# Transformer encoder block with two attention branches and sixteen routed experts

A Trainium2 kernel in raw Bass, and a series of changes to it. Each change is traced through the code, then its result is given.

A common list of steps drives the compute engines through modulation, attention, output projection, routing and top-k. After it, every engine runs a loop over the experts, of 15 trips on sync and 16 on the others. In that loop gpsimd gathers token rows into `xeS` and `xeP` by indirect DMA, the tensor engine transposes them and runs the gate, up and down matmuls, the scalar and vector engines evacuate PSUM, and gpsimd scatter-adds `yeS` and `yeP` into `acc_d`. The sync engine streams twelve weight chunks per expert through six `ring` slots. Semaphore counts that are linear in `e` order the engines; on gpsimd, `gate` writes `spare` and counts `gated` after each group of waits.

## The inputs

The reference program's inputs, by name, type and shape:

~~~text
x_prompt: float32 [1, 256, 1024]
x_sample: float32 [1, 1024, 1024]
c_prompt: float32 [1, 1024]
c_sample: float32 [1, 1024]
w_ada: float32 [1, 1024, 6144]
b_ada: float32 [1, 6144]
norm1_g: float32 [1, 1024]
w_in: float32 [1, 1024, 3584]
q_norm_g: float32 [1, 64]
k_norm_g: float32 [1, 64]
sink: float32 [1, 8]
w_branch_a: float32 [1, 512, 1024]
w_branch_b: float32 [1, 512, 1024]
w_out: float32 [1, 1024, 1024]
norm2_g: float32 [1, 1024]
w_router: float32 [1, 1024, 16]
w_e_gate: float32 [1, 16, 1024, 2048]
w_e_up: float32 [1, 16, 1024, 2048]
w_e_down: float32 [1, 16, 2048, 1024]
rel_bias: float32 [32, 8]
norm_f_g: float32 [1024]
~~~

## The kernel

This version passes the check below. Parts that the changes do not touch are left out, as marked.

~~~python
from contextlib import ExitStack
import numpy as np
import concourse.bass as bass
from concourse import mybir
F32 = mybir.dt.float32
U32 = mybir.dt.uint32
ALU = mybir.AluOpType
ACT = mybir.ActivationFunctionType
AX = mybir.AxisListType
P = 128
D = 1024
KD = D // P
SEQ, DEC = 256, 1024
TOK = SEQ + DEC
NT = TOK // P
PT_TILES = SEQ // P
HD = 64
NPAIR = 4
QKV = 1536
WIN = 128
N_BUCKETS, MAX_DISTANCE = 32, 128
GRID_W, THETA = 64, 10000.0
NE = 16
CAP_S, CAP_P = 2 * DEC // NE, 2 * SEQ // NE
SLOTS = CAP_S + CAP_P
FF = 2048
KF = FF // P
EPS = 1e-6
NEG = -1e30
RELW = 511
CH = 4096
def rope_tables():
    t = np.arange(DEC)
    inv = (THETA ** (-np.arange(0, 32, 2, dtype=np.float32) / np.float32(32))).astype(np.float32)
    row = (t // GRID_W).astype(np.float32)[:, None] * inv
    col = (t % GRID_W).astype(np.float32)[:, None] * inv
    c = np.concatenate([np.cos(row), np.cos(row), np.cos(col), np.cos(col)], 1).astype(np.float32)
    s = np.concatenate([-np.sin(row), np.sin(row), -np.sin(col), np.sin(col)], 1).astype(np.float32)
    return tuple(np.ascontiguousarray(x.reshape(8, P, HD).transpose(1, 0, 2)) for x in (c, s))
# ... lines 40 to 52 left out
def group_of(t):
    return 0 if t < PT_TILES else 1
def attention_items():
    items = []
    for br in (0, 1):
        for lo, hi in ((0, PT_TILES), (PT_TILES, NT)):
            for qt in range(lo, hi):
                kts = list(range(lo, hi)) if br == 0 else list(range(max(lo, qt - 1), min(hi, qt + 2)))
                items += [(br, j, qt, kts) for j in range(NPAIR)]
    return items
# ... lines 63 to 105 left out
def t_jobs(step, items):
# ... lines 107 to 113 left out
    if k == "T":
        return [(step, (hh, a)) for hh in range(2) for a in range(0, len(items[step[1]][3]), 4)]
    if k == "I":
        return [(step, n) for n in range(4)]
    return []
def encoder(nc, x_p, x_s, c_p, c_s, w_ada, b_ada, n1g, w_in, qg, kg, sink, w_ba, w_bb, w_out, n2g, w_router,
            w_gate, w_up, w_down, rel_bias, nfg, rope_c, rope_s, onehot, y_p, y_s):
    items = attention_items()
    NI = len(items)
# ... lines 123 to 131 left out
    acc_d = [nc.dram_tensor("acc_prompt", [SEQ, D], F32).ap(), nc.dram_tensor("acc_sample", [DEC, D], F32).ap()]
    xn_d = [nc.dram_tensor("xn_prompt", [SEQ, D], F32).ap(), nc.dram_tensor("xn_sample", [DEC, D], F32).ap()]
    brow_d = nc.dram_tensor("bias_rows", [P * 8 * RELW + 8], F32)
    def token_rows(d, t):
        g = group_of(t)
        r = (t - (PT_TILES if g else 0)) * P
        return d[g][r:r + P, :]
    with ExitStack() as ctx:
        def sb(name, shape, dt=F32):
            return ctx.enter_context(nc.sbuf_tensor(name, shape, dt))
        def sem(name):
            return ctx.enter_context(nc.semaphore(name))
        arena = sb("arena", [P, 50688])
        def at(o, *dims):
            n = int(np.prod(dims))
            v = arena[:, o:o + n]
            if len(dims) == 2:
                v = v.rearrange("p (a b) -> p a b", a=dims[0])
            if len(dims) == 3:
                v = v.rearrange("p (a b c) -> p a b c", a=dims[0], b=dims[1])
            if len(dims) == 4:
                v = v.rearrange("p (a b c d) -> p a b c d", a=dims[0], b=dims[1], c=dims[2])
            return v
        hT = at(0, KD, TOK)
        qT = at(10240, 2, NPAIR, TOK)
        kz = at(20480, 2, 2, TOK)
        V = at(25600, 2, NT, P)
# ... lines 159 to 176 left out
        PT = at(R4 + 4096, 2, 8, P)
# ... lines 178 to 187 left out
        xn2 = at(24576, 2, D)
        h2T = [at(26624, KD, P), at(46592, KD, P)]
        affS = at(47616, DEC)[0:NE]
        ring = [0, 4096, 8192, 12288, 16384, R3]
        B = R3 + CH
        hidT = at(B, KF, SLOTS)
        xeT = at(B + 2560, KD, SLOTS)
        yeT = at(B + 3840, KD, SLOTS)
        xeS, xeP = at(B + 5120, D), at(B + 6144, D)[0:CAP_P]
        yeS, yeP = at(B + 7168, D), at(B + 8192, D)[0:CAP_P]
        gt2b = at(B + 9216, 2, D)
        sil = at(B + 11264, 2, SLOTS)
        nfb = at(B + 12288, D)
        fin = at(0, NT, D)
        finy = at(10240, NT, D)
        ident = sb("ident", [P, P])
        ones = sb("ones", [P, P])
        vec = sb("vec", [80, P])
        spare = sb("spare", [P, 1])
        vecT = sb("vecT", [P, 80])
        modT = sb("modT", [P, 48, 2])
        A1 = sb("A1", [P, KD, 2])
        A2 = sb("A2", [P, KD, 2])
        cS = sb("cS", [P, KD, 32])
        sel = sb("sel", [P, 2])
        wr = sb("wr", [P, KD, NE])
        gains = sb("gains", [P, 2, HD])
        snk = sb("snk", [P, 8])
        nsnk = sb("nsnk", [P, 8])
        relc = sb("relc", [32, 8])
        st = sb("st", [P, 2, 2, 8])
        rs = sb("rs", [P, 2, 8])
        qs = sb("qs", [P, 5, 10])
        affP = sb("affP", [NE, SEQ])
        lg = sb("lg", [P, 2, NE])
        af = sb("af", [P, 2, NE])
        rst = sb("rst", [P, 2, 4])
# ... lines 225 to 231 left out
        ps = ctx.enter_context(nc.psum_tensor("ps", [P, 8, 512], F32))
# ... lines 233 to 259 left out
        a2_ready, dg_ready, gt_ready = sem("a2_ready"), sem("dg_ready"), sem("gt_ready")
        mw_in, wo_in = [sem("mw_in0"), sem("mw_in1")], [sem("wo_in0"), sem("wo_in1")]
        m_done, sig_ready, mm_ready, merged_ready = sem("m_done"), sem("sig_ready"), sem("mm_ready"), sem("merged_ready")
        out_done, out_free = sem("out_done"), sem("out_free")
        xo_in = [sem("xo_in0"), sem("xo_in1")]
        x1_ready, xn2_ready = sem("x1_ready"), sem("xn2_ready")
        x1_out, xn2_out = [sem("x1_out0"), sem("x1_out1")], [sem("xn2_out0"), sem("xn2_out1")]
        h2_ready, r_done, rmax, rexp, aff_ready, affT_ready = (sem("h2_ready"), sem("r_done"), sem("rmax"), sem("rexp"),
                                                               sem("aff_ready"), sem("affT_ready"))
        topk_ready, idx_ready = sem("topk_ready"), sem("idx_ready")
        w_ld = [sem(f"w_ld{n}") for n in range(6)]
        nf_in = sem("nf_in")
        cidx = sem("cidx")
        gat = [sem("gat_p"), sem("gat_s")]
        sca = [sem("sca_p"), sem("sca_s")]
        xe_done, xe_ready = sem("xe_done"), sem("xe_ready")
        gu_done, sil_done, hid_done = sem("gu_done"), sem("sil_done"), sem("hid_done")
        dn_done, yT_done = sem("dn_done"), sem("yT_done")
        yt_done, ye_done, gated = sem("yt_done"), sem("ye_done"), sem("gated")
        experts_done = sem("experts_done")
        f_in = [sem(f"f_in{n}") for n in range(NT)]
        f_ss, f_v, f_sq, y_ready, y_out = sem("f_ss"), sem("f_v"), sem("f_sq"), sem("y_ready"), sem("y_out")
        def bank_of(n):
            return 5 + n % 3
        order = {s: n for n, s in enumerate(steps)}
        before = lambda kind, s: sum(1 for x in steps[:order[s]] if x[0] == kind)
        n_exp = lambda i, hh: 2 * i + hh + 1
        n_add = lambda i, hh: 2 * sum(1 for x in items[:i] if x[0] == 1) + hh + 1
        last_v_pt = [sum(-(-len(x[3]) // 4) for x in items[:i + 1]) for i in range(NI)]
        block = ctx.enter_context(nc.Block())
        @block.sync
        def _(sp):
            rows = [(0, 8, c_p[0].rearrange("(r p) -> r p", p=P)), (8, 8, c_s[0].rearrange("(r p) -> r p", p=P)),
                    (16, 48, b_ada[0].rearrange("(r p) -> r p", p=P)),
                    (64, 8, n1g[0].rearrange("(r p) -> r p", p=P)), (72, 8, n2g[0].rearrange("(r p) -> r p", p=P))]
            for r, n, src in rows:
                sp.dma_start(vec[r:r + n, :], src).then_inc(small_in, 16)
            sp.dma_start(relc[:], rel_bias).then_inc(small_in, 16)
            sp.dma_start(oneh, onehot).then_inc(small_in, 16)
            for t in range(2):
                sp.dma_start(xt[:, t], token_rows(x_d, t)).then_inc(x_in[t], 16)
            for c in range(4):
                sp.dma_start(at(ada_slot[c], KD, 512), ada_v[:, :, c * 512:(c + 1) * 512]).then_inc(ada_in[c], 16)
            sp.dma_start(gains[:, 0], qg[0].partition_broadcast(P)).then_inc(table_in, 16)
            sp.dma_start(gains[:, 1], kg[0].partition_broadcast(P)).then_inc(table_in, 16)
            sp.dma_start(snk[:], sink[0].partition_broadcast(P)).then_inc(table_in, 16)
            sp.dma_start(tabs[:, 0], rope_c).then_inc(table_in, 16)
            sp.dma_start(tabs[:, 1], rope_s).then_inc(table_in, 16)
# ... lines 308 to 348 left out
            def chunk_src(e, c):
                if c < 8:
                    w = (w_gate, w_up)[c % 2]
                    return w[0, e].rearrange("(k p) n -> p k n", p=P)[:, :, (c // 2) * 512:(c // 2 + 1) * 512]
                return w_down[0, e].rearrange("(k p) n -> p k n", p=P)[:, :, (c - 8) * 256:(c - 7) * 256]
            def load_chunk(e, c):
                s = c % 6
                dst = at(ring[s], KD, 512) if c < 8 else at(ring[s], KF, 256)
                sp.dma_start(dst, chunk_src(e, c)).then_inc(w_ld[s], 16)
            for t in range(2):
                sp.dma_start(xo[:, t], token_rows(x_d, t)).then_inc(xo_in[t], 16)
            for t in range(NT):
                if t + 2 < NT:
                    sp.wait_ge(x1_ready, t + 1)
                    sp.dma_start(xo[:, t % 2], token_rows(x_d, t + 2)).then_inc(xo_in[t % 2], 16)
                if t < 5:
                    load_chunk(0, t)
            sp.wait_ge(out_done, NT)
            load_chunk(0, 5)
            sp.wait_ge(gt_ready, 8)
            sp.dma_start(nfb, nfg.partition_broadcast(P)).then_inc(nf_in, 16)
            def used(e, c):
                return (gu_done, 16 * e + 4 * (c // 2) + 4) if c < 8 else (dn_done, 8 * e + 2 * (c - 8) + 2)
            with sp.Fori(0, NE - 1) as e:
                for s in (0, 3, 5):
                    sp.wait_ge(*used(e, s))
                    load_chunk(e, 6 + s)
                    load_chunk(e, 6 + (s ^ 1))
                for s in (0, 2, 3, 4, 5):
                    sp.wait_ge(*used(e, 6 + s))
                    load_chunk(e + 1, s)
                    if s == 0:
                        load_chunk(e + 1, 1)
            for s in range(6):
                sp.wait_ge(*used(NE - 1, s))
                load_chunk(NE - 1, 6 + s)
            sp.wait_ge(dn_done, 8 * NE)
            sp.wait_ge(sca[0], 16 * NE)
            sp.wait_ge(sca[1], 16 * NE)
            for t in range(NT):
                sp.dma_start(fin[:, t], token_rows(acc_d, t)).then_inc(f_in[t], 16)
            for t in range(NT):
                sp.wait_ge(y_ready, t + 1)
                sp.dma_start(token_rows(y_d, t), finy[:, t]).then_inc(y_out, 16)
            sp.wait_ge(y_out, 16 * NT)
        @block.gpsimd
        def _(gp):
            gp.memset(ident[:], 0.0).then_inc(const, 1)
            gp.memset(sel[:], 0.0).then_inc(const, 1)
            gp.memset(ones[:], 1.0).then_inc(const, 1)
            gp.memset(cS[:], 0.0).then_inc(const, 1)
            gp.wait_ge(const, 4)
            gp.affine_select(out=ident[:], in_=ident[:], compare_op=ALU.not_equal, fill=1.0, base=0,
# ... lines 402 to 408 left out
            for s in steps:
# ... lines 410 to 414 left out
                if k == "R":
                    i = s[1]
                    w = len(items[i][3]) * P
                    for hh in range(2):
                        gp.wait_ge(rinv_ready, 2 * i + hh + 1)
                        p_ = Pb[:, i % 2, hh, 0:w]
                        gp.tensor_scalar(p_, p_, st[:, i % 2, hh, 3:4], None, ALU.mult).then_inc(pn_ready, 1)
                if k == "M":
                    n = (s[1] * 3 + s[2])
                    w = 256 if s[2] == 2 else 512
                    gp.wait_ge(mm_ready, n + 1)
                    gp.tensor_tensor(merged[:, s[1], s[2] * 512:s[2] * 512 + w], sig[:, n % 2, 0, 0:w],
                                     sig[:, n % 2, 1, 0:w], ALU.add).then_inc(merged_ready, 1)
                if k in ("XO",):
                    t = s[1]
                    gp.wait_ge(xn2_ready, t + 1)
                    gp.dma_start(token_rows(xn_d, t), xn2[:, t % 2]).then_inc(xn2_out[t % 2], 16)
                    gp.dma_start(token_rows(acc_d, t), x1[:, t % 2]).then_inc(x1_out[t % 2], 16)
            def gather(e_idx):
                for b, dst in ((1, xeS), (0, xeP)):
                    gp.indirect_dma_start(out=dst, out_offset=None, in_=xn_d[b],
                                          in_offset=bass.IndirectOffsetOnAxis(ap=gidx[b][:, 0:1], axis=0))\
                        .then_inc(gat[b], 16)
            def gate(n=None):
                if n is not None:
                    gp.wait_ge(gated, n)
                gp.tensor_tensor(spare[:, 0:1], ones[:, 0:1], ones[:, 1:2], ALU.add).then_inc(gated, 1)
            for b in range(2):
                gp.wait_ge(xn2_out[b], 16 * (NT // 2))
                gp.wait_ge(x1_out[b], 16 * (NT // 2))
            gp.wait_ge(idx_ready, 4)
            for b in range(2):
                gp.tensor_copy(gidx[b][:], idx[b][:, 0:1]).then_inc(cidx, 1)
            gp.wait_ge(cidx, 2)
            gather(0)
            gate()
            with gp.Fori(0, NE) as e:
                for b in range(2):
                    gp.wait_ge(gat[b], 16 * e + 16)
                gp.wait_ge(xe_done, 3 * e + 3)
                gate(4 * e + 1)
                for b in range(2):
                    gp.tensor_copy(gidx[b][:], idx[b][:, bass.ds(e + 1, 1)]).then_inc(cidx, 1)
                    gp.tensor_copy(sidx[b][:], idx[b][:, bass.ds(e, 1)]).then_inc(cidx, 1)
                gp.wait_ge(cidx, 4 * e + 6)
                gate(4 * e + 2)
                gather(e)
                gp.wait_ge(ye_done, 4 * e + 5)
                gate(4 * e + 3)
                for b, src in ((1, yeS), (0, yeP)):
                    gp.indirect_dma_start(out=acc_d[b], out_offset=bass.IndirectOffsetOnAxis(ap=sidx[b][:, 0:1], axis=0),
                                          in_=src, in_offset=None, compute_op=ALU.add).then_inc(sca[b], 16)
                gp.wait_ge(sca[0], 16 * e + 16)
                gp.wait_ge(sca[1], 16 * e + 16)
                gate(4 * e + 4)
            gp.wait_ge(gat[0], 16 * NE + 16)
            gp.wait_ge(gat[1], 16 * NE + 16)
        @block.scalar
        def _(ac):
            def job(s, n=0):
                j = job_at[(s, n)]
                ac.wait_ge(t_done, j + 1)
                return ps[:, bank_of(j)], t_free[j % 3]
            for s in steps:
                k = s[0]
                if k == "vec":
                    b, free = job(s)
                    ac.wait_ge(const, 4)
                    ac.activation(cS[:, :, 0:2].rearrange("p k g -> p g k"),
                                  b[:, 0:16].rearrange("p (g k) -> p g k", g=2), ACT.Silu).then_inc(cs_ready, 1)
                    ac.activation(vecT[:], b[:, 0:80], ACT.Copy).then_inc(free, 1)
                if k == "br":
                    b, free = job(s)
                    ac.activation(brow[:, s[1], :], b[:, 0:RELW], ACT.Copy).then_inc(brow_ready, 1)
                if k == "AR":
                    c = s[1]
                    b, free = job(s)
                    if c >= 2:
                        ac.wait_ge(t_done, job_at[(("AC", c - 2), 0)] + 1)
                    ac.activation((modrow0 if c < 4 else modrow1)[:, c % 2], b, ACT.Copy).then_inc(modrow_ready, 1)
                if k == "XP":
                    t = s[1]
# ... lines 497 to 502 left out
                if k == "G":
# ... lines 504 to 507 left out
                    for c in range(3):
# ... lines 509 to 511 left out
                        if c:
                            v0 = 128 if c == 1 else 384
                            if t == 0:
                                ac.wait_ge(kz_zero, 1)
# ... lines 516 to 518 left out
                        elif c == 1:
                            ac.activation(raw[:, 512:640], b[:, 0:P], ACT.Copy)
                            ins = ac.activation(rawB[:, :, 0, :], b[:, 256:512].rearrange("p (j d) -> p j d", j=NPAIR),
                                                ACT.Copy)
                        else:
                            ac.activation(rawB[:, :, 1, :], b[:, 0:256].rearrange("p (j d) -> p j d", j=NPAIR), ACT.Copy)
                            ins = ac.activation(raw[:, 1280:1408], b[:, 256:384], ACT.Copy)
# ... lines 526 to 530 left out
                if k == "Q":
                    t = s[1]
                    for br in range(2):
                        b, free = job(s, br)
                        ac.activation(qT[:, br, :, t * P:(t + 1) * P], b.rearrange("p (j q) -> p j q", j=NPAIR),
                                      ACT.Copy, scale=1.0 if br == 0 else HD ** -0.5).then_inc(free, 1)
                if k == "S":
                    i = s[1]
                    br, j, qt, kts = items[i]
                    w = len(kts) * P
                    for hh in range(2):
                        h = j + 4 * hh
                        ac.wait_ge(nm_ready, 2 * i + hh + 1)
                        p_ = Pb[:, i % 2, hh, 0:w]
                        src = p_ if br else ps[:, 2 * hh:2 * hh + 2].rearrange("p a b -> p (a b)")[:, 0:w]
                        ac.activation(p_, src, ACT.Exp, bias=st[:, i % 2, hh, 0:1],
                                      accum_out=st[:, i % 2, hh, 1:2]).then_inc(e_done, 1)
                        if br:
                            ac.activation(st[:, i % 2, hh, 2:3], snk[:, h:h + 1], ACT.Exp,
                                          bias=st[:, i % 2, hh, 0:1]).then_inc(es_done, 1)
                if k == "T":
                    i = s[1]
# ... lines 553 to 592 left out
            with ac.Fori(0, NE) as e:
                for f in range(KF):
                    ac.wait_ge(gu_done, 16 * e + f + 1)
                    if f >= 2:
                        ac.wait_ge(hid_done, 16 * e + f - 1)
                    ac.activation(sil[:, f % 2], ps[:, f % 3, 0:SLOTS], ACT.Silu).then_inc(sil_done, 1)
                for d in range(KD):
                    ac.wait_ge(dn_done, 8 * e + d + 1)
                    ac.activation(yeT[:, d, :], ps[:, 3 + d % 2, 0:SLOTS], ACT.Copy).then_inc(yT_done, 1)
            for t in range(NT):
# ... lines 603 to 607 left out
        def _(ve):
            count = [0]
            def link(ins):
                count[0] += 1
                ins.then_inc(chain, 1)
                ve.wait_ge(chain, count[0])
            def job(s, n=0):
                j = job_at[(s, n)]
                ve.wait_ge(t_done, j + 1)
                return ps[:, bank_of(j)], t_free[j % 3]
            def mod_affine(A, gain0, m):
                link(ve.tensor_scalar(A[:], modT[:, m:m + KD, :], 1.0, None, ALU.add))
                for g in range(2):
                    link(ve.tensor_tensor(A[:, :, g], A[:, :, g], vecT[:, gain0:gain0 + KD], ALU.mult))
            def norm_in(n):
                ve.wait_ge(ssq, n + 1)
                t = n % NT
                ve.tensor_scalar(rs[:, t % 2, 1:2], rs[:, t % 2, 0:1], 1.0 / D, EPS, ALU.mult, ALU.add).then_inc(rms_in, 1)
                ve.wait_ge(rms_sqrt, n + 1)
                link(ve.reciprocal(rs[:, t % 2, 3:4], rs[:, t % 2, 2:3]))
            def modulate(s, dst, A, sh, g):
                for half in range(2):
                    b, free = job(s, half)
                    for q in range(4):
                        kk = half * 4 + q
                        ins = ve.tensor_scalar(dst(kk), b[:, q * P:(q + 1) * P], A[:, kk, g:g + 1],
                                               modT[:, sh + kk, g:g + 1], ALU.mult, ALU.add)
                    ins.then_inc(free, 1)
            def topk(b, a):
                n = (CAP_P, CAP_S)[b] // 8
                for r in range(n):
                    v = top[b][:, r * 8:r * 8 + 8]
                    link(ve.max(v, a))
                    ve.max_index(ti[b][:, r * 8:r * 8 + 8], v, a)
                    link(ve.match_replace(a, v, a, -1.0))
                ve.tensor_copy(tif[b][:], ti[b][:]).then_inc(topk_ready, 1)
# ... lines 644 to 650 left out
            for s in steps:
                k = s[0]
                if k == "AC":
# ... lines 654 to 657 left out
                    ve.tensor_tensor(modT[:, 4 * c:4 * c + 4, :], b[:, 0:8].rearrange("p (n g) -> p n g", n=4),
                                     vecT[:, 16 + 4 * c:20 + 4 * c].unsqueeze(2).to_broadcast([P, 4, 2]),
                                     ALU.add).then_inc(mod_ready, 1)
                if k == "A1":
                    ve.wait_ge(mod_ready, 4)
# ... lines 663 to 680 left out
                if k == "XP":
                    t = s[1]
                    norm_in(t)
                    ve.tensor_scalar(xn[:, t % 2], xt[:, t % 2], rs[:, t % 2, 3:4], None, ALU.mult).then_inc(xn_ready, 1)
                if k == "X":
                    t = s[1]
                    modulate(s, lambda kk: hT[:, kk, t * P:(t + 1) * P], A1, 0, group_of(t))
                if k == "N":
# ... lines 689 to 695 left out
                    link(ve.tensor_reduce(qs[:, 0], sq, AX.X, ALU.add))
                    ve.tensor_scalar(qs[:, 1], qs[:, 0], 1.0 / HD, EPS, ALU.mult, ALU.add).then_inc(q_in, 1)
                    ve.wait_ge(q_sqrt, t + 1)
                    link(ve.reciprocal(qs[:, 3], qs[:, 2]))
# ... lines 700 to 717 left out
                    ve.tensor_tensor(out[:, 0:8].rearrange("p (j v) d -> p v j d", v=2),
                                     r10[:, 0:8].rearrange("p (v j) d -> p v j d", v=2),
                                     t2[:, 0:8].rearrange("p (v j) d -> p v j d", v=2), ALU.add)
                    ve.tensor_tensor(out[:, 8:10], r10[:, 8:10], t2[:, 8:10], ALU.add).then_inc(qf_ready, 1)
                if k == "Q":
                    t = s[1]
# ... lines 724 to 731 left out
                if k == "S":
# ... lines 733 to 735 left out
                    for hh in range(2):
# ... lines 737 to 742 left out
                        else:
                            ve.wait_ge(bias_in, 16)
                            b0 = (kts[0] - qt + 1) * P
                            p_ = Pb[:, i % 2, hh, 0:w]
                            ve.tensor_tensor(p_, src, biasm[:, h, b0:b0 + w], ALU.add).then_inc(b_done, 1)
                            ve.wait_ge(b_done, n_add(i, hh))
                            link(ve.tensor_reduce(nm, p_, AX.X, ALU.max, negate=True))
                            ve.tensor_tensor(nm, nm, nsnk[:, h:h + 1], ALU.min).then_inc(nm_ready, 1)
                if k == "R":
                    i = s[1]
                    br = items[i][0]
                    for hh in range(2):
                        ve.wait_ge(e_done, 2 * i + hh + 1)
                        f = st[:, i % 2, hh]
                        den = f[:, 1:2]
                        if br:
                            ve.wait_ge(es_done, n_add(i, hh))
                            link(ve.tensor_tensor(den, f[:, 1:2], f[:, 2:3], ALU.add))
                        ve.reciprocal(f[:, 3:4], den).then_inc(rinv_ready, 1)
                if k == "T":
# ... lines 763 to 769 left out
                if k == "GT":
# ... lines 771 to 776 left out
                    for q in range(4):
                        mm = m0 + (n % 2) * 4 + q
                        ins = ve.tensor_scalar(dg[:, n % 2, q, :], ident[:], modT[:, mm, g:g + 1], None, ALU.mult)
                    ins.then_inc(dg_ready, 1)
                if k == "M":
                    n = s[1] * 3 + s[2]
                    w = 256 if s[2] == 2 else 512
                    for b in range(2):
                        ve.wait_ge(sig_ready, 2 * n + 2)
# ... lines 786 to 788 left out
                if k == "XO":
                    t = s[1]
                    g = group_of(t)
                    ve.wait_ge(out_done, t + 1)
                    ve.wait_ge(xo_in[t % 2], 16 * (t // 2 + 1))
                    if t >= 2:
# ... lines 795 to 797 left out
                    ve.wait_ge(out_free, t + 1)
                    ve.tensor_tensor(x1[:, t % 2], x1[:, t % 2], xo[:, t % 2], ALU.add).then_inc(x1_ready, 1)
                    norm_in(NT + t)
                    ve.tensor_scalar(xn2[:, t % 2], x1[:, t % 2], rs[:, t % 2, 3:4], None, ALU.mult).then_inc(xn2_ready, 1)
                if k == "X2":
                    t = s[1]
                    modulate(s, lambda kk: h2T[t % 2][:, kk, :], A2, 24, group_of(t))
                if k == "RT":
# ... lines 806 to 809 left out
                    link(ve.reciprocal(rst[:, t % 2, 2:3], rst[:, t % 2, 1:2]))
                    ve.tensor_scalar(af[:, t % 2], lg[:, t % 2], rst[:, t % 2, 2:3], None, ALU.mult).then_inc(aff_ready, 1)
                if k == "AT":
                    t = s[1]
                    b, free = job(s)
                    if t < PT_TILES:
                        dst = affP[:, t * P:(t + 1) * P]
                    else:
                        dst = affS[:, (t - PT_TILES) * P:(t - PT_TILES + 1) * P]
                    link(ve.tensor_copy(dst, b[0:NE, 0:P]))
                    ve.engine_nop().then_inc(free, 1)
                if k == "K":
                    topk(s[1], affP[:] if s[1] == 0 else affS)
                if k == "I":
                    for n in range(4):
                        b, free = job(s, n)
                        g, what = n // 2, n % 2
                        c = (CAP_P, CAP_S)[g]
                        dst = gv[g][:] if what else idx[g][:, 0:NE]
                        ve.tensor_copy(dst, b[0:c, 0:NE]).then_inc(idx_ready, 1)
            def xe_evac(wait_n, jobs_done):
                for b3 in range(3):
                    ve.wait_ge(xe_done, jobs_done + b3 + 1)
                    for d in range(3 * b3, min(3 * b3 + 3, KD)):
                        o = (d - 3 * b3) * SLOTS
                        for g, a, z in ((1, 0, CAP_S), (0, CAP_S, SLOTS)):
                            ins = ve.tensor_scalar(xeT[:, d, a:z], ps[:, 5 + b3, o + a:o + z], A2[:, d, g:g + 1],
                                                   modT[:, 24 + d, g:g + 1], ALU.mult, ALU.add)
                    ins.then_inc(xe_ready, 1)
            xe_evac(0, 0)
            ve.memset(rst[:, 0, 0:1], 0.0).then_inc(ye_done, 1)
            with ve.Fori(0, NE) as e:
                for f in range(KF):
                    ve.wait_ge(sil_done, 16 * e + f + 1)
                    ve.tensor_tensor(hidT[:, f, :], sil[:, f % 2], ps[:, f % 3, SLOTS:2 * SLOTS], ALU.mult)\
                        .then_inc(hid_done, 1)
                xe_evac(0, 3 * e + 3)
                ve.wait_ge(gated, 4 * e + 1)
                for n, (g, half, bank) in enumerate(((1, 0, 3), (1, 1, 4), (0, 0, 5), (0, 1, 6))):
                    c = (CAP_P, CAP_S)[g]
                    ve.wait_ge(yt_done, 4 * e + n + 1)
                    ve.scalar_tensor_tensor(out=(yeP, yeS)[g][0:c, half * 512:half * 512 + 512], in0=ps[0:c, bank],
                                            scalar=gv[g][:, bass.ds(e, 1)], in1=gt2b[0:c, g, half * 512:half * 512 + 512],
                                            op0=ALU.mult, op1=ALU.mult).then_inc(ye_done, 1)
            ve.wait_ge(nf_in, 16)
            for t in range(NT):
                ve.wait_ge(f_ss, t + 1)
                ve.tensor_scalar(rs[:, t % 2, 5:6], rs[:, t % 2, 4:5], 1.0 / D, EPS, ALU.mult, ALU.add).then_inc(f_v, 1)
                ve.wait_ge(f_sq, t + 1)
                link(ve.reciprocal(rs[:, t % 2, 7:8], rs[:, t % 2, 6:7]))
                ve.scalar_tensor_tensor(out=finy[:, t], in0=fin[:, t], scalar=rs[:, t % 2, 7:8], in1=nfb,
                                        op0=ALU.mult, op1=ALU.mult).then_inc(y_ready, 1)
        @block.tensor
        def _(pe):
            freed = {}
            uses = [0, 0, 0]
            for n, (s, _) in enumerate(jobs):
# ... lines 867 to 874 left out
                elif s[0] == "I":
                    freed[n] = (idx_ready, jobs[n][1] + 1)
                else:
                    uses[n % 3] += 1
                    freed[n] = (t_free[n % 3], uses[n % 3])
            def bank(s, n=0):
                j = job_at[(s, n)]
                if j >= 3:
                    pe.wait_ge(*freed[j - 3])
                return ps[:, bank_of(j)]
            def drained():
                for q in range(3):
                    pe.wait_ge(*freed[last_job[0] - q])
            last_job = [0]
            for s in steps:
# ... lines 890 to 903 left out
                if k == "AR":
                    c = s[1]
                    b = bank(s)
                    if c == 0:
                        pe.wait_ge(cs_ready, 1)
                    pe.wait_ge(ada_in[c] if c < 4 else ada_in[4 + (c - 4) % 3], 16 if c < 4 else 16 * ((c - 4) // 3 + 1))
                    wv = at(ada_slot[c], KD, 512)
                    for kk in range(KD):
# ... lines 912 to 915 left out
                if k == "AC":
# ... lines 917 to 919 left out
                    pe.wait_ge(const, 9)
                    mr = (modrow0 if c < 4 else modrow1)[:, c % 2]
                    for q in range(4):
                        ins = pe.matmul(b[:, 2 * q:2 * q + 2], mr[:, q * P:(q + 1) * P], sel[:], start=(q == 0), stop=True,
                                        skip_group_check=True)
                    ins.then_inc(t_done, 1)
                if k in ("X", "X2"):
                    t = s[1]
                    pe.wait_ge(xn_ready if k == "X" else xn2_ready, t + 1)
                    src = (xn if k == "X" else xn2)[:, t % 2]
                    for half in range(2):
                        b = bank(s, half)
# ... lines 932 to 1040 left out
                if k == "O":
# ... lines 1042 to 1047 left out
                    for h in range(2):
                        pe.wait_ge(wo_in[h], 16)
                        for kk in range(KD):
                            ins = pe.matmul(ps[:, 2 * (t % 2) + h], merged[:, kk, t * P:(t + 1) * P], wo[h][:, kk, :],
                                            start=(kk == 0), stop=(kk == KD - 1))
                    ins.then_inc(out_done, 1)
                if k == "RT":
                    t = s[1]
# ... lines 1056 to 1070 left out
                if k == "I":
                    pe.wait_ge(topk_ready, 2)
                    for n in range(4):
                        b = bank(s, n)
                        g, what = n // 2, n % 2
                        c = (CAP_P, CAP_S)[g]
                        pe.transpose(b[0:c, 0:NE], (top if what else tif)[g][:], ident[0:NE, 0:NE]).then_inc(t_done, 1)
            def xe_transposes():
                for b3 in range(3):
                    for d in range(3 * b3, min(3 * b3 + 3, KD)):
                        o = (d - 3 * b3) * SLOTS
                        pe.transpose(ps[:, 5 + b3, o:o + CAP_S], xeS[:, d * P:(d + 1) * P], ident[:])
                        ins = pe.transpose(ps[:, 5 + b3, o + CAP_S:o + SLOTS], xeP[:, d * P:(d + 1) * P],
                                           ident[0:CAP_P, 0:CAP_P])
                    ins.then_inc(xe_done, 1)
            pe.wait_ge(idx_ready, 4)
            pe.wait_ge(gat[0], 16)
            pe.wait_ge(gat[1], 16)
            xe_transposes()
            with pe.Fori(0, NE) as e:
                pe.wait_ge(xe_ready, 3 * e + 3)
                for f in range(KF):
# ... lines 1093 to 1095 left out
                    for half, c in enumerate((cg, cu)):
# ... lines 1097 to 1099 left out
                        for kk in range(KD):
                            ins = pe.matmul(ps[:, f % 3, half * SLOTS:(half + 1) * SLOTS],
                                            wv[:, kk, (f % 4) * P:(f % 4 + 1) * P], xeT[:, kk, :],
                                            start=(kk == 0), stop=(kk == KD - 1))
                    ins.then_inc(gu_done, 1)
                pe.wait_ge(hid_done, 16 * e + 16)
                pe.wait_ge(ye_done, 4 * e + 1)
                for d in range(KD):
                    c = 8 + d // 2
# ... lines 1109 to 1113 left out
                    for kf in range(KF):
                        ins = pe.matmul(ps[:, 3 + d % 2, 0:SLOTS], wv[:, kf, (d % 2) * P:(d % 2 + 1) * P], hidT[:, kf, :],
                                        start=(kf == 0), stop=(kf == KF - 1))
                    ins.then_inc(dn_done, 1)
                pe.wait_ge(gat[0], 16 * e + 32)
                pe.wait_ge(gat[1], 16 * e + 32)
                xe_transposes()
                pe.wait_ge(yT_done, 8 * e + 8)
                for n, (g, half, bk) in enumerate(((1, 0, 3), (1, 1, 4), (0, 0, 5), (0, 1, 6))):
# ... lines 1123 to 1125 left out
                    for q in range(4):
                        ins = pe.transpose(ps[0:z - a, bk, q * P:(q + 1) * P], yeT[:, half * 4 + q, a:z], ident[:])
                    ins.then_inc(yt_done, 1)
_INS = ["x_prompt", "x_sample", "c_prompt", "c_sample", "w_ada", "b_ada", "norm1_g", "w_in", "q_norm_g", "k_norm_g",
        "sink", "w_branch_a", "w_branch_b", "w_out", "norm2_g", "w_router", "w_e_gate", "w_e_up", "w_e_down",
        "rel_bias", "norm_f_g"]
def kernel(**inputs):
# ... lines 1133 to 1137 left out
    for name, a in [(n, inputs[n]) for n in _INS] + [("rope_c", cos), ("rope_s", sin), ("onehot", bucket_onehot())]:
        a = np.ascontiguousarray(a)
        arrays[name] = a
        args.append(nc.dram_tensor(name, a.shape, mybir.dt.from_np(a.dtype), kind="ExternalInput").ap())
    for name, shape in (("y_prompt", (1, SEQ, D)), ("y_sample", (1, DEC, D))):
        args.append(nc.dram_tensor(name, shape, F32, kind="ExternalOutput").ap())
# ... lines 1144 to 1147 left out
~~~

## The check

Each version is built for the chip and then run in the instruction-level simulator with its race detector on. The run must end, and the outputs must be finite and agree with the reference within bounds. A version can fail by a data race (a PSUM bank conflict among them), a semaphore race, a deadlock, NaN or inf, wrong values, a read of memory that it has not written, or a refusal by the build. The simulator fills memory that was never written with NaN and refuses most reads of bytes that still belong to an earlier tile.

## Change 1, to the kernel above

~~~diff
--- before.py
+++ after.py
@@ -203,7 +203,6 @@
         ident = sb("ident", [P, P])
         ones = sb("ones", [P, P])
         vec = sb("vec", [80, P])
-        spare = sb("spare", [P, 1])
         vecT = sb("vecT", [P, 80])
         modT = sb("modT", [P, 48, 2])
         A1 = sb("A1", [P, KD, 2])
@@ -275,7 +274,7 @@
         xe_done, xe_ready = sem("xe_done"), sem("xe_ready")
         gu_done, sil_done, hid_done = sem("gu_done"), sem("sil_done"), sem("hid_done")
         dn_done, yT_done = sem("dn_done"), sem("yT_done")
-        yt_done, ye_done, gated = sem("yt_done"), sem("ye_done"), sem("gated")
+        yt_done, ye_done, ye_free = sem("yt_done"), sem("ye_done"), sem("ye_free")
         experts_done = sem("experts_done")
         f_in = [sem(f"f_in{n}") for n in range(NT)]
         f_ss, f_v, f_sq, y_ready, y_out = sem("f_ss"), sem("f_v"), sem("f_sq"), sem("y_ready"), sem("y_out")
@@ -286,6 +285,10 @@
         n_exp = lambda i, hh: 2 * i + hh + 1
         n_add = lambda i, hh: 2 * sum(1 for x in items[:i] if x[0] == 1) + hh + 1
         last_v_pt = [sum(-(-len(x[3]) // 4) for x in items[:i + 1]) for i in range(NI)]
+        settled = [0]
+        def settle(eng, e):
+            settled[0] += 1
+            eng.snap(e * 3 + settled[0])
         block = ctx.enter_context(nc.Block())
         @block.sync
         def _(sp):
@@ -435,10 +438,6 @@
                     gp.indirect_dma_start(out=dst, out_offset=None, in_=xn_d[b],
                                           in_offset=bass.IndirectOffsetOnAxis(ap=gidx[b][:, 0:1], axis=0))\
                         .then_inc(gat[b], 16)
-            def gate(n=None):
-                if n is not None:
-                    gp.wait_ge(gated, n)
-                gp.tensor_tensor(spare[:, 0:1], ones[:, 0:1], ones[:, 1:2], ALU.add).then_inc(gated, 1)
             for b in range(2):
                 gp.wait_ge(xn2_out[b], 16 * (NT // 2))
                 gp.wait_ge(x1_out[b], 16 * (NT // 2))
@@ -447,26 +446,27 @@
                 gp.tensor_copy(gidx[b][:], idx[b][:, 0:1]).then_inc(cidx, 1)
             gp.wait_ge(cidx, 2)
             gather(0)
-            gate()
+            gp.memset(st[:, 0, 0, 0:1], 0.0).then_inc(ye_free, 1)
             with gp.Fori(0, NE) as e:
-                for b in range(2):
-                    gp.wait_ge(gat[b], 16 * e + 16)
+                gp.wait_ge(gat[0], 16 * e + 16)
+                gp.wait_ge(gat[1], 16 * e + 16)
                 gp.wait_ge(xe_done, 3 * e + 3)
-                gate(4 * e + 1)
+                settle(gp, e)
                 for b in range(2):
                     gp.tensor_copy(gidx[b][:], idx[b][:, bass.ds(e + 1, 1)]).then_inc(cidx, 1)
                     gp.tensor_copy(sidx[b][:], idx[b][:, bass.ds(e, 1)]).then_inc(cidx, 1)
                 gp.wait_ge(cidx, 4 * e + 6)
-                gate(4 * e + 2)
+                settle(gp, e)
                 gather(e)
                 gp.wait_ge(ye_done, 4 * e + 5)
-                gate(4 * e + 3)
+                settle(gp, e)
                 for b, src in ((1, yeS), (0, yeP)):
                     gp.indirect_dma_start(out=acc_d[b], out_offset=bass.IndirectOffsetOnAxis(ap=sidx[b][:, 0:1], axis=0),
                                           in_=src, in_offset=None, compute_op=ALU.add).then_inc(sca[b], 16)
                 gp.wait_ge(sca[0], 16 * e + 16)
                 gp.wait_ge(sca[1], 16 * e + 16)
-                gate(4 * e + 4)
+                settle(gp, e)
+                gp.memset(st[:, 0, 0, 0:1], 0.0).then_inc(ye_free, 1)
             gp.wait_ge(gat[0], 16 * NE + 16)
             gp.wait_ge(gat[1], 16 * NE + 16)
         @block.scalar
@@ -844,7 +844,7 @@
                     ve.tensor_tensor(hidT[:, f, :], sil[:, f % 2], ps[:, f % 3, SLOTS:2 * SLOTS], ALU.mult)\
                         .then_inc(hid_done, 1)
                 xe_evac(0, 3 * e + 3)
-                ve.wait_ge(gated, 4 * e + 1)
+                ve.wait_ge(ye_free, e + 1)
                 for n, (g, half, bank) in enumerate(((1, 0, 3), (1, 1, 4), (0, 0, 5), (0, 1, 6))):
                     c = (CAP_P, CAP_S)[g]
                     ve.wait_ge(yt_done, 4 * e + n + 1)
~~~

The change removes `gate`, `gated` and `spare`, follows the waits in the gpsimd expert loop with `settle` snaps, and signals the vector engine through `ye_free` from a memset of `st`. Two things are to be checked: whether each `settle` keeps the copies, `gather` and scatter-add behind the waits before it, and whether `ye_free` reaches `e + 1` only once `yeS` and `yeP` may be overwritten.

On the `gp` queue the waits come first, then the snap, then the work. In trip e, `gat` at 16e+16 and `xe_done` at 3e+3 precede the four copies. `cidx` at 4e+6, which is 2 + 4(e+1), precedes `gather(e)`, and `ye_done` at 4e+5 precedes the scatter-add. The Trainium skill, page "DMA: Bandwidth & Descriptors", places a DMA's wait on the issuing sequencer before dispatch, and Pool's queue is strict FIFO. `settle` returns no value to any of these lines, so the waits themselves hold the work back.

The first memset makes `ye_free` 1 before any scatter. Trip e-1 issues its memset after both `sca` counts reach 16e, so e+1 means that e scatter-adds have read `yeS` and `yeP`.

The memsets also share one column of `st`. Vector waits for `ye_free` at e+1 before raising `ye_done` to 4e+5, and `gp` waits for that before the next memset. The attention's `Exp` calls that read `st` end earlier, because every `rinv_ready` that `gp` awaited follows `e_done` and `es_done`.

Verdict: it passes the check.

Result: the version passed the check.

## Change 2, to the kernel above

~~~diff
--- before.py
+++ after.py
@@ -457,10 +457,10 @@
                     gp.tensor_copy(gidx[b][:], idx[b][:, bass.ds(e + 1, 1)]).then_inc(cidx, 1)
                     gp.tensor_copy(sidx[b][:], idx[b][:, bass.ds(e, 1)]).then_inc(cidx, 1)
                 gp.wait_ge(cidx, 4 * e + 6)
-                gate(4 * e + 2)
+                gate()
                 gather(e)
                 gp.wait_ge(ye_done, 4 * e + 5)
-                gate(4 * e + 3)
+                gate()
                 for b, src in ((1, yeS), (0, yeP)):
                     gp.indirect_dma_start(out=acc_d[b], out_offset=bass.IndirectOffsetOnAxis(ap=sidx[b][:, 0:1], axis=0),
                                           in_=src, in_offset=None, compute_op=ALU.add).then_inc(sca[b], 16)
~~~

The change drops the wait on `gated` from the two middle `gate` calls of the gpsimd expert loop, leaving their `tensor_tensor` and increment. Two things are to be checked: whether each write of `spare` is still ordered after the previous `gate` write, and whether `gather` and the scatter-add still start only after the `cidx` and `ye_done` waits before them.

Trip e writes `spare[:, 0:1]` four times. The second write follows `gp.wait_ge(cidx, 4 * e + 6)`. The copies behind that count are queued after the first write on a strict FIFO, and the `gidx[1]` copy covers all CAP_S = 128 partitions, so the first write is complete.

Between the second and the third write stands only the wait on `ye_done` at 4e+5. Vector raises it after `gated` at 4e+1, a count reached before this trip's first `gate`, and after `yt_done`, which PE reaches through `gat` at 16e+32. `gat` reports the gather, which depends on the `cidx` copies. To the detector, the gather's completion says nothing of the second write. The newest Pool compute instruction known finished is the last copy. Already at e = 0 the third write of `spare` is unordered with the second.

`gather(e)` and the scatter-add keep their `cidx` and `ye_done` waits. By the Trainium skill, page "GPSIMD Engine Reference", each core serves its own partitions in turn, and both writes store 2.0, so a chip would be unharmed. The detector still finds a data race.

Verdict: it fails with a data race.

Result: the version failed with a data race.

~~~text
RaceCondition: Single-core race (core 0)
WRITE(spare) without proper synchronization with prior op WRITE(spare) which is Pool instruction #232, but this WRITE is only synchronized with Pool instructions through #231.
Prior Instruction I-812 :  PL TensorTensor wait:S[cidx]>=R[Pool_tmp_809] out=[dt.float32@spare_set:[[1, 128], [1, 1]]] in=[dt.float32@ones_set:[[128, 128], [1, 1]], dt.float32@ones_set+1:[[128, 128], [1, 1]]] op=AluOpType.add  update:S[gated]++1
Current Instruction I-822 :  PL TensorTensor wait:S[ye_done]>=R[Pool_tmp_819] out=[dt.float32@spare_set:[[1, 128], [1, 1]]] in=[dt.float32@ones_set:[[128, 128], [1, 1]], dt.float32@ones_set+1:[[128, 128], [1, 1]]] op=AluOpType.add  update:S[gated]++1
~~~

## Change 3, on top of change 1

~~~diff
--- before.py
+++ after.py
@@ -285,10 +285,11 @@
         n_exp = lambda i, hh: 2 * i + hh + 1
         n_add = lambda i, hh: 2 * sum(1 for x in items[:i] if x[0] == 1) + hh + 1
         last_v_pt = [sum(-(-len(x[3]) // 4) for x in items[:i + 1]) for i in range(NI)]
-        settled = [0]
-        def settle(eng, e):
-            settled[0] += 1
-            eng.snap(e * 3 + settled[0])
+        def wait_apart(eng, waits, past):
+            values = [(x, eng.snap(v)) for x, v in waits]
+            eng.wait_ge(*past)
+            for x, v in values:
+                eng.wait_ge(x, v)
         block = ctx.enter_context(nc.Block())
         @block.sync
         def _(sp):
@@ -448,24 +449,17 @@
             gather(0)
             gp.memset(st[:, 0, 0, 0:1], 0.0).then_inc(ye_free, 1)
             with gp.Fori(0, NE) as e:
-                gp.wait_ge(gat[0], 16 * e + 16)
-                gp.wait_ge(gat[1], 16 * e + 16)
-                gp.wait_ge(xe_done, 3 * e + 3)
-                settle(gp, e)
+                wait_apart(gp, [(gat[0], 16 * e + 16), (gat[1], 16 * e + 16), (xe_done, 3 * e + 3)], (idx_ready, 4))
                 for b in range(2):
                     gp.tensor_copy(gidx[b][:], idx[b][:, bass.ds(e + 1, 1)]).then_inc(cidx, 1)
                     gp.tensor_copy(sidx[b][:], idx[b][:, bass.ds(e, 1)]).then_inc(cidx, 1)
-                gp.wait_ge(cidx, 4 * e + 6)
-                settle(gp, e)
+                wait_apart(gp, [(cidx, 4 * e + 6)], (idx_ready, 4))
                 gather(e)
-                gp.wait_ge(ye_done, 4 * e + 5)
-                settle(gp, e)
+                wait_apart(gp, [(ye_done, 4 * e + 5)], (idx_ready, 4))
                 for b, src in ((1, yeS), (0, yeP)):
                     gp.indirect_dma_start(out=acc_d[b], out_offset=bass.IndirectOffsetOnAxis(ap=sidx[b][:, 0:1], axis=0),
                                           in_=src, in_offset=None, compute_op=ALU.add).then_inc(sca[b], 16)
-                gp.wait_ge(sca[0], 16 * e + 16)
-                gp.wait_ge(sca[1], 16 * e + 16)
-                settle(gp, e)
+                wait_apart(gp, [(sca[0], 16 * e + 16), (sca[1], 16 * e + 16)], (idx_ready, 4))
                 gp.memset(st[:, 0, 0, 0:1], 0.0).then_inc(ye_free, 1)
             gp.wait_ge(gat[0], 16 * NE + 16)
             gp.wait_ge(gat[1], 16 * NE + 16)
~~~

The change replaces the `settle` calls in the gpsimd expert loop with `wait_apart`, which snaps the thresholds, waits on `idx_ready`, then performs the real waits. Two things are to be checked: whether every snapped threshold still holds this iteration's value when its wait runs, and whether the copies, `gather`, scatter-add and `ye_free` memset stay behind those waits with no register instruction after them.

`wait_apart` runs inside the `Fori` body, so each trip computes its thresholds anew from `e`. The first call keeps three at once, 16e+16 twice and 3e+3; the later calls keep one, one and two. Between the snaps and the real waits stands only `gp.wait_ge(idx_ready, 4)` in the form `eng.wait_ge(*past)`, which has a constant threshold and rewrites none of the snapped values. The same count was awaited before the loop, so it passes at once. `e` advances at the back edge, after every use, so each threshold belongs to its own trip.

After the last real wait the next line is a copy, `gather(e)`, the scatter-add or the memset. `bass.ds(e + 1, 1)` depends on `e` alone, and anything computed for it stands behind the waits in queue order. The counts match: `cidx` is 2 + 4(e+1), `ye_done` is 1 + 4(e+1), and `sca` is 16(e+1).

The memset of `st` therefore follows the landed scatter-add. It also follows the preceding memset, because vector awaits `ye_free` at e+1 before giving the four `ye_done` increments that `gp` awaits.

Verdict: it passes the check.

Result: the version passed the check.

## Change 4, to the kernel above

~~~diff
--- before.py
+++ after.py
@@ -452,7 +452,7 @@
                 for b in range(2):
                     gp.wait_ge(gat[b], 16 * e + 16)
                 gp.wait_ge(xe_done, 3 * e + 3)
-                gate(4 * e + 1)
+                gate()
                 for b in range(2):
                     gp.tensor_copy(gidx[b][:], idx[b][:, bass.ds(e + 1, 1)]).then_inc(cidx, 1)
                     gp.tensor_copy(sidx[b][:], idx[b][:, bass.ds(e, 1)]).then_inc(cidx, 1)
~~~

The change drops the wait on `gated` from the first `gate` call of each gpsimd expert iteration, leaving its `tensor_tensor` and increment. Two things are to be checked: whether this write of `spare` is ordered after the one by the preceding `gate`, across the loop's back edge too, and whether the copies into `gidx` and `sidx` still follow the `gat` and `xe_done` waits.

Before the loop, `gather(0)` is issued, then `gate()` writes `spare[:, 0:1]` and raises `gated` to 1. At e = 0 the next write of `spare` now stands behind `gat[0]` and `gat[1]` at 16 and `xe_done` at 3. `gat` reports `gather(0)`, which was issued before that `gate()` and depends on the copies counted by `cidx` at 2. `xe_done` comes from PE's first `xe_transposes()`, which waits for `idx_ready` and the same `gat`. Vector's `gated` wait lies later, behind `xe_evac(0, 3 * e + 3)`. So these waits prove Pool compute work only up to the two initial copies, and the two writes of `spare` are unordered. Later trips have the same gap across the back edge, but the first trip meets it first.

The copies into `gidx` and `sidx` hold: the `gat` and `xe_done` waits remain in front of them on Pool's FIFO.

The Trainium skill, page "GPSIMD Engine Reference", has each core finish its share of one instruction before starting the next. Both writes store 2.0 to the same partitions, so a chip would not be harmed, but the detector requires a semaphore and reports a data race.

Verdict: it fails with a data race.

Result: the version failed with a data race.

~~~text
RaceCondition: Single-core race (core 0)
WRITE(spare) without proper synchronization with prior op WRITE(spare) which is Pool instruction #226, but this WRITE is only synchronized with Pool instructions through #223.
Prior Instruction I-770 :  PL TensorTensor out=[dt.float32@spare_set:[[1, 128], [1, 1]]] in=[dt.float32@ones_set:[[128, 128], [1, 1]], dt.float32@ones_set+1:[[128, 128], [1, 1]]] op=AluOpType.add  update:S[gated]++1
Current Instruction I-787 :  PL TensorTensor wait:S[xe_done]>=R[Pool_tmp_784] out=[dt.float32@spare_set:[[1, 128], [1, 1]]] in=[dt.float32@ones_set:[[128, 128], [1, 1]], dt.float32@ones_set+1:[[128, 128], [1, 1]]] op=AluOpType.add  update:S[gated]++1
~~~
